# A change to a kernel

A Trainium2 kernel in Tile. Each change is traced through the code before it is run; then its result is given, and at the end why.

## The inputs

From the reference program:

~~~python
D_MODEL = 1024
BATCH = 1
SEQ = 1024
DEPTH = 1
DEC_BATCH = 8
DEC_SEQ = 1
PAST_LEN = 2048
PAGE_SIZE = 128
HEAD_DIM = 64
HEADS_PER_GROUP = 4
GROUPS = ((128, 1), (512, 4), (2048, 16))
N_GROUPS = len(GROUPS)
N_HEADS = HEADS_PER_GROUP * N_GROUPS
ATTN_WIDTH = N_HEADS * HEAD_DIM
ATTN_OUT_WIDTH = HEADS_PER_GROUP * HEAD_DIM
ROT_DIM = HEAD_DIM // 4
ROPE_THETA = 500000.0
C_CONV = D_MODEL
CONV_WIDTH = 31
D_FF = 2816
FFN_CONV_WIDTH = 3
EPS = 1e-6
NEG = -1e30
IN_WIDTH = 2 * C_CONV + 3 * ATTN_WIDTH + 2 * D_MODEL
SPLITS = (C_CONV, 2 * C_CONV, 2 * C_CONV + ATTN_WIDTH, 2 * C_CONV + 2 * ATTN_WIDTH,
          2 * C_CONV + 3 * ATTN_WIDTH, 2 * C_CONV + 3 * ATTN_WIDTH + D_MODEL)
kernel_name = 'hybrid_conformer_conv_dilated_swa_convffn_step'
_drawn_inputs = setup_inputs
def setup_inputs(seed: int = 0) -> dict:
    key = jax.random.key(seed)
    ks = iter(jax.random.split(key, 32))
    def nrm(shape, scale):
        return scale * jax.random.normal(next(ks), shape, jnp.float32)
    L = DEPTH
    w0, w1, w2 = GROUPS[0][0], GROUPS[1][0], GROUPS[2][0]
    kvs = lambda w: (L, DEC_BATCH, min(w, PAST_LEN), HEADS_PER_GROUP, HEAD_DIM)
    return {
        'x_prompt': nrm((BATCH, SEQ, D_MODEL), 1.0),
        'x_sample': nrm((DEC_BATCH, DEC_SEQ, D_MODEL), 1.0),
        'state_conv': nrm((L, DEC_BATCH, CONV_WIDTH - 1, C_CONV), 0.5),
        'cache_k_w128': nrm(kvs(w0), 1.0),
        'cache_v_w128': nrm(kvs(w0), 1.0),
        'cache_k_w512': nrm(kvs(w1), 1.0),
        'cache_v_w512': nrm(kvs(w1), 1.0),
        'cache_k_w2048': nrm(kvs(w2), 1.0),
        'cache_v_w2048': nrm(kvs(w2), 1.0),
        'state_ffn_conv': nrm((L, DEC_BATCH, FFN_CONV_WIDTH - 1, 2 * D_FF), 1.0),
        'g_mix': 1.0 + nrm((L, D_MODEL), 0.05),
        'w_in': nrm((L, D_MODEL, IN_WIDTH), D_MODEL ** -0.5),
        'w_dw': nrm((L, CONV_WIDTH, C_CONV), CONV_WIDTH ** -0.5),
        'b_dw': nrm((L, C_CONV), 0.02),
        'ln_g': 1.0 + nrm((L, C_CONV), 0.05),
        'ln_b': nrm((L, C_CONV), 0.02),
        'w_conv_out': nrm((L, C_CONV, D_MODEL), C_CONV ** -0.5),
        'w_attn_out': nrm((L, ATTN_OUT_WIDTH, D_MODEL), ATTN_OUT_WIDTH ** -0.5),
        'w_out': nrm((L, D_MODEL, D_MODEL), D_MODEL ** -0.5),
        'g_ffn': 1.0 + nrm((L, D_MODEL), 0.05),
        'w_up': nrm((L, D_MODEL, 2 * D_FF), D_MODEL ** -0.5),
        'w_fdw': nrm((L, FFN_CONV_WIDTH, 2 * D_FF), FFN_CONV_WIDTH ** -0.5),
        'b_fdw': nrm((L, 2 * D_FF), 0.02),
        'w_down': nrm((L, D_FF, D_MODEL), D_FF ** -0.5),
        'g_final': 1.0 + nrm((D_MODEL,), 0.05),
    }
def setup_inputs(seed=0):
    import zlib
    import numpy as np
    out = dict(_drawn_inputs(seed))
    spreads = {}
    factors = {'b_dw': 4.141, 'ln_g': 2.758, 'ln_b': 8.0, 'b_fdw': 4.031}
    for name, (base, spread) in spreads.items():
        noise = np.random.default_rng([zlib.crc32(name.encode()), seed]).standard_normal(out[name].shape)
        drawn = base * np.exp(spread * noise) if base else spread * noise
        out[name] = __import__('jax').numpy.asarray(drawn.astype(out[name].dtype))
    for name, factor in factors.items():
        out[name] = (out[name] * factor).astype(out[name].dtype)
    return out
~~~

## The kernel

This version passes the check below. Parts that the changes do not touch are left out, as marked.

~~~python
from collections import deque
from contextlib import ExitStack
import numpy as np
import concourse.bass as bass
import concourse.tile as tile
from concourse import mybir
from concourse._compat import with_exitstack
F32 = mybir.dt.float32
F32R = mybir.dt.float32r
AF = mybir.ActivationFunctionType
ALU = mybir.AluOpType
AX = mybir.AxisListType
P = 128
# ... lines 14 to 17 left out
NC3 = 3
CW = T // NC3
KB = DM // P
DFF = 2816
NPAIR = DFF // P
# ... lines 23 to 32 left out
EARLY = 300
GAPS = (4, 3, 2)
LAG = 1
PACE = 3
POOLK = (0, 1, 2, 3)
TURNS = ((0, 0, 0, 1, 1, 1), (2, 2, 2, 2, 2, 3))
LD = 9
RATES = (2.6, 2)
R5 = 2.5
RA = (2.5, 2.5, 3, 3)
OMAJOR = 2
B_RATE = 1
# ... lines 45 to 51 stand in the diff
class Queue:
    def __init__(self, engine, tie):
        self.engine, self.tie, self.held, self.last = engine, tie, False, None
    def __getattr__(self, name):
        op = getattr(self.engine, name)
        def issue(*args, **kwargs):
            ins = op(*args, **kwargs)
            if self.held:
                self.tie(self.last, ins)
                self.last = ins
            return ins
        return issue
@with_exitstack
def trunk_step(ctx: ExitStack, tc: tile.TileContext, A: dict):
    nc = tc.nc
    PS = bass.MemoryType.PSUM
    DR = bass.MemoryType.DRAM
    const = ctx.enter_context(tc.tile_pool(name="const", bufs=1))
    wp = ctx.enter_context(tc.tile_pool(name="wp", bufs=2))
    blk = ctx.enter_context(tc.tile_pool(name="blk", bufs=NSLOT))
    small = ctx.enter_context(tc.tile_pool(name="small", bufs=2))
    dram = ctx.enter_context(tc.tile_pool(name="dram", bufs=1, space=DR))
    psb = [tc.alloc_tile_pool(name="psa", bufs=1, space=PS)]
    ph = [tc.alloc_tile_pool(name="ph0", bufs=2)]
    def scratch(name, tag, w=4 * P):
        return ph[0].tile([P, w], F32, tag=tag, name=name)
# ... lines 78 to 80 left out
    def bank(name, tag="mm"):
        return psb[0].tile([P, 512], F32, tag=tag, name=name, bufs=psn[0][tag])
    def two_banks(name):
        return psb[0].tile([P, 2, 512], F32, tag="s", name=name, bufs=1)
    def wide(name):
        return psb[0].tile([P, NC3, 512], F32, tag="wide", name=name, bufs=2)
    def half_wide(name):
        return psb[0].tile([P, 512], F32, tag="wide", name=name, bufs=2)
    def v3(ap):
        return ap.rearrange("p (a b) -> p a b", a=NC3)
    later, second, third, taps = deque(), deque(), deque(), deque()
# ... lines 92 to 101 left out
    def pump():
        for _ in range(1 + len(later) // LD):
            advance(later)
        for _ in range(B_RATE):
            advance(second)
# ... lines 107 to 112 left out
    def drain():
        while later or second or third or taps:
# ... lines 115 to 123 left out
    pace = [PACE]
    anchor = [None]
    def after(first, then):
        if first is not None:
            tc.add_manual_dep(
                then.ins, first.ins.name,
# ... lines 130 to 132 left out
    def ready(first, then):
        tc.add_manual_dep(
            then.ins, first.ins.name,
            mybir.DependencyInfo(mybir.DependencyClass.Sync, mybir.DependencyReason.DATA),
            reason="together",
        )
# ... lines 139 to 142 left out
    def fetch_w(src, name):
        n = src.shape[-1]
        raw = wp.tile([P, 1024], F32, tag="raw", name=f"raw_{name}")[:, :n]
        return raw, nc.sync.dma_start(raw, src)
    def w_tiles(name):
        return [wp.tile([P, 1024], F32R, tag=n, name=f"{n}_{name}", bufs=WB) for n in ("hi", "lo")]
    def split_w(raw, name, extra=False):
        if extra:
            hi, lo = (slot(f"{n}_{name}", F32R, 1024) for n in ("hi", "lo"))
        else:
            hi, lo = (t[:, :raw.shape[-1]] for t in w_tiles(name))
# ... lines 154 to 159 stand in the diff
        w = split_w(raw, name, extra)
        paced(d)
        return w
    def paced(d):
        n_weights[0] += 1
        if n_weights[0] % pace[0] == 0 and cache_jobs:
            dst, s = cache_jobs.pop(0)
            after(d, nc.sync.dma_start(dst, s))
    def product(ps, w, off, xh, xl, c, ks=None, late=False, behind=None):
        n = len(xh)
        sl = cs(c) if isinstance(c, int) else c
        m = sl.stop - sl.start
        ks = ks or range(n)
        passes = [(k, i) for k in ks for i in range(3)]
        if late:
            passes = [(k, i) for k in ks for i in range(2)] + [(k, 2) for k in ks]
        for k, i in passes:
            wk = w[i // 2][:, (off + k) * P:(off + k + 1) * P]
            xk = (xl if i == 1 else xh)[k][:, sl]
            ins = nc.tensor.matmul(ps[:, :m], wk, xk, start=(k == 0 and i == 0), stop=(k == n - 1 and i == 2))
            after(behind, ins)
        return ins
    def mm_blocks(jobs, xh, xl):
        for c in range(NC3):
            for w, off, name, evac in jobs:
                ps = bank(f"{name}_{c}")
                product(ps, w, off, xh, xl, c)
                evac(c, ps[:, :CW])
                pump()
    def mm_wide(jobs, xh, xl, order):
        tiles = [wide(name) for _, _, name, _ in jobs]
        for j, c in order:
            w, off, _, evac = jobs[j]
            product(tiles[j][:, c, :], w, off, xh, xl, c)
            if c == NC3 - 1:
                evac(tiles[j][:, :, :CW])
    ONE = ((0, 0), (0, 1), (0, 2))
    def split(src, hi, lo):
        act.activation(hi, src, AF.Copy)
        dve.tensor_tensor(out=lo, in0=src, in1=hi.bitcast(F32), op=ALU.subtract)
# ... lines 200 to 210 left out
        ps = bank(f"tm_{name}", "t")
# ... lines 212 to 214 left out
    def group_starts(*groups):
        return [c * CW + off for c in groups for off in TOFF]
    def rsqrt(ps, tmp):
        y, r, u = tmp
        act.activation(y, ps, AF.Sqrt, bias=eps_col)
        dve.reciprocal(r, y)
        dve.scalar_tensor_tensor(u, r, -0.5, r, ALU.mult, ALU.mult)
        dve.scalar_tensor_tensor(y, ps, EPS, u, ALU.add, ALU.mult)
        dve.scalar_tensor_tensor(r, y, 1.5, r, ALU.add, ALU.mult)
# ... lines 224 to 227 left out
    def spread(r, name, behind=None, n=CW, d=None, tag="s"):
        offs = offsets(n)
        m = len(offs)
        d = (scratch(f"diag_{name}", "sm", m * P) if d is None else d).rearrange("p (a b) -> p a b", a=m)
        dve.tensor_tensor(
# ... lines 233 to 235 left out
            op=ALU.mult,
        )
        ps = bank(f"sp_{name}", tag)
        for j, off in enumerate(offs):
            after(behind, nc.tensor.matmul(ps[:, off:off + P], onesm, d[:, j, :], start=True, stop=True))
        return ps[:, :n]
    def add_square(s, x, sl, first, name):
# ... lines 243 to 261 left out
    w_in = A["w_in"]
# ... lines 263 to 270 left out
    hh = [slot(f"hh{k}", F32R) for k in range(KB)]
    hl = [slot(f"hl{k}", F32R) for k in range(KB)]
    first_w, x_rows = [], []
    def load_rows(c):
        for off in TOFF:
# ... lines 276 to 306 left out
    def first_rows(c):
        for i in range(3 * c, 3 * c + 3):
            sq = scratch(f"sq_n1{i}", "ca", T)
            act.activation(sq[:, :DM], x_rows[i], AF.Square, scale=DM ** -0.5, accum_out=x_sum[:, i:i + 1])
        ps = spread(token_rstd(x_sum[:, 3 * c:3 * c + 3], f"n1{c}"), f"n1{c}", end[c])
        return lambda: act.activation(rows1[:, cs(c)], ps, AF.Copy)
    def first_evac(blocks, c):
        for i in blocks:
            dve.tensor_tensor(out=first_out[i][:, cs(c)], in0=pss[c, i][:, :CW], in1=rows1[:, cs(c)], op=ALU.mult)
    def rescale(c):
        rms_rows(xs, c, rows1[:, cs(c)], G_MIX, hh, hl, "n1")
    R1, R2 = (0, 1, 2), (3, 4)
    hold(True)
    hi0 = wp.tile([P, 1024], F32R, tag="hi", name="hi_ag0", bufs=WB)
    lo0 = wp.tile([P, 1024], F32R, tag="lo", name="lo_ag0", bufs=WB)
    act.activation(hi0[:, PARTS[0]], raw0[:, PARTS[0]], AF.Copy)
# ... lines 323 to 325 left out
    dve.tensor_tensor(out=lo0, in0=raw0, in1=hi0.bitcast(F32), op=ALU.subtract)
    ws = [(hi0, lo0), split_w(first_w[0], "al0"), split_w(first_w[1], "ag1")]
# ... lines 328 to 344 left out
    ws += [split_w(first_w[2], "al1"), split_w(first_w[3], "ag2")]
# ... lines 346 to 349 left out
    anchor[0] = dve.tensor_tensor(out=first_out[1], in0=first_out[1], in1=first_out[0], op=ALU.mult)
    hold(False)
    for c in range(NC3):
# ... lines 353 to 355 left out
    nc.vector.tensor_tensor(out=first_out[3], in0=first_out[3], in1=first_out[2], op=ALU.mult)
# ... lines 357 to 363 left out
    def history():
        for i in range(2):
# ... lines 366 to 368 left out
            for k in range(4):
                nc.vector.tensor_tensor(out=t[:, k], in0=t[:, k],
                                        in1=wdw[:, 4 * i + k, 0:30].unsqueeze(1).broadcast_to([P, NS, 30]), op=ALU.mult)
                if k % 2:
                    yield
            nc.vector.tensor_reduce(out=hsum[:, 4 * i:4 * i + 4, :], in_=t, op=ALU.add, axis=AX.X)
            yield
    def rows_copy(dst, src, b0, b1, lead, part=(0, 1)):
        s = src[b0:b1, lead:].rearrange("b (p f) -> p b f", p=P)
        d = dst[b0:b1].rearrange("b (p f) -> p b f", p=P)
        n = s.shape[-1] // part[1]
        f = slice(part[0] * n, (part[0] + 1) * n)
        return d[:, :, f], s[:, :, f]
    for w in WINS:
        step, parts = {128: (8, 1), 512: (2, 1), 2048: (1, 2)}[w]
        for kv in "kv":
            for b in range(0, NS, step):
                for part in range(parts):
                    cache_jobs.append(rows_copy(A[f"o_{kv}{w}"], A[f"cache_{kv}{w}"], b, b + step, 256, (part, parts)))
    cache_jobs.append(rows_copy(A["o_convs"], A["state_conv"], 0, NS, DM))
    cache_jobs.append(rows_copy(A["o_ffns"], A["state_ffn"], 0, NS, 2 * DFF))
    u_dram = [dram.tile([P, T], F32, name=f"u_dram{k}") for k in range(KB)]
# ... lines 391 to 397 stand in the diff
        def ev_gate(c, ps):
            nc.scalar.activation(sg[:, cs(c)], ps, AF.Sigmoid)
        def ev_lin(c, ps):
            anchor[0] = nc.vector.tensor_tensor(out=u[:, cs(c)], in0=ps, in1=sg[:, cs(c)], op=ALU.mult)
        def store():
            nc.gpsimd.dma_start(u_dram[j], u)
            nc.gpsimd.dma_start(A["o_u"][j], u[:, SEQ - 30:T])
        return ev_gate, ev_lin, store
    def conv_wide(j):
# ... lines 407 to 410 left out
        nc.gpsimd.tensor_scalar(acc[:, :SEQ], u[:, :SEQ], w[:, 30:31], pv[:, B_DW, j:j + 1], ALU.mult, ALU.add)
        yield
        for d in range(1, 31):
            after(anchor[0], nc.vector.scalar_tensor_tensor(
                acc[:, d:SEQ], u[:, :SEQ - d], w[:, 30 - d:31 - d], acc[:, d:SEQ], ALU.mult, ALU.add))
            yield
        r = small.tile([P, NS], F32, tag="hr", name=f"hr{j}")
        nc.vector.scalar_tensor_tensor(r, u[:, SEQ:T], w[:, 30:31], hsum[:, j, :], ALU.mult, ALU.add)
        nc.vector.tensor_scalar(acc[:, SEQ:T], r, pv[:, B_DW, j:j + 1], None, ALU.add)
        if j == 0:
            nc.scalar.activation(c_sum, acc, AF.Copy)
        else:
            nc.vector.tensor_tensor(out=c_sum, in0=c_sum, in1=acc, op=ALU.add)
        nc.gpsimd.dma_start(c_dram[j], acc)
    glus = [glu(0, *first_out[:2]), glu(1, *first_out[2:4]), glu(2, first_out[4])]
    for j in range(KB):
        if j > 2:
            glus.append(glu(j))
# ... lines 429 to 431 left out
        if j == 0:
            taps.append(history())
            rate[0] = RATES[0]
        glus[j][2]()
        taps.append(conv_wide(j))
# ... lines 437 to 444 left out
    def rope(t, g, name):
        p = slot(f"{name}p")
        nc.vector.stream_shuffle(p, t, [i ^ 8 for i in range(32)])
        nc.vector.tensor_tensor(out=t, in0=t, in1=rope_c, op=ALU.mult)
        nc.vector.tensor_tensor(out=p, in0=p, in1=rope_s, op=ALU.mult)
        if g == 0:
            nc.vector.tensor_tensor(out=t, in0=t, in1=p, op=ALU.add)
            return t
        r = slot(f"{name}r")
        nc.vector.tensor_tensor(out=major(r, g), in0=perm(t, g), in1=perm(p, g), op=ALU.add)
        nc.vector.tensor_tensor(out=r[:, SEQ:T], in0=t[:, SEQ:T], in1=p[:, SEQ:T], op=ALU.add)
        return r
    def copy_to(t, scale):
        def ev(c, ps):
            nc.scalar.activation(t[:, cs(c)], ps, AF.Copy, scale=scale)
        return ev
# ... lines 461 to 472 left out
    def attention_unit(g, p):
# ... lines 474 to 489 left out
        ot = slot(f"ot{b}", F32, 8 * OW).rearrange("p (i c) -> p i c", c=OW)
        def values():
            ps = two_banks(f"vtr{b}")
            for i in range(8):
                nc.tensor.transpose(ps[:, i // 4, i % 4 * P:(i % 4 + 1) * P], vt[:, i * P:(i + 1) * P], ident)
            nc.scalar.activation(v, ps.rearrange("p h (i c) -> p (h i) c", c=P), AF.Copy)
# ... lines 496 to 503 stand in the diff
            mx = ot[:, i, 2 * HALF:2 * HALF + 2]
            den = ot[:, i, 2 * HALF + 2:2 * HALF + 4]
            sps = two_banks(f"s{b}{i}")
            for h in range(2):
                hs = slice(h * HALF, (h + 1) * HALF)
                after(run[0], nc.tensor.matmul(sps[:, h, :nk], q[hs, i * P:(i + 1) * P], k[hs, k0:k0 + nk],
                                               start=True, stop=True))
            for products in extra:
                products(sps[:2 * NS, 0, 2 * P:3 * P + 1])
            extra.clear()
            for h in range(2):
                nc.vector.tensor_tensor_reduce(
                    out=sm[:, h, :nk], in0=sps[:, h, :nk], in1=mask, scale=1.0, scalar=-3e38,
                    op0=ALU.add, op1=ALU.max, accum_out=mx[:, h:h + 1])
            nm = small.tile([P, 2], F32, tag="nm", name=f"nm{b}{i}")
            anchor[0] = nc.vector.tensor_scalar(nm, mx, -1.0, None, ALU.mult)
            probs[i] = scratch(f"pr{b}{i}", "pr").rearrange("p (h k) -> p h k", h=2)
# ... lines 521 to 527 stand in the diff
                for kb in range(nk // P):
                    o = h * nk + kb * P
                    ins = nc.tensor.transpose(tps[:, o:o + P], probs[i][:, h, kb * P:(kb + 1) * P], ident)
                    ready(exps[i], ins)
                    after(run[0], ins)
# ... lines 533 to 558 stand in the diff
            elif g == 1:
                nc.gpsimd.dma_start(
                    o_dram[g][p].rearrange("(b j r) c -> j r b c", j=P, r=4),
                    ot.rearrange("p (r b) c -> p r b c", b=2))
            else:
                dst = o_dram[g][p].rearrange("(m t a) c -> a m t c", m=HALF, a=2)
                for a in range(2):
                    nc.gpsimd.dma_start(dst[a], ot[a * HALF:(a + 1) * HALF])
        def sample_scores():
# ... lines 568 to 570 left out
            qb = small.tile([P, 2 * NS * (NS + 1)], F32, tag="qb", name=f"qb{b}", bufs=1)
            nc.gpsimd.memset(qb, 0.0)
            qv = qb[:, :NS * (2 * NS + 1)].rearrange("p (b x) -> p b x", x=2 * NS + 1)
            for h in range(2):
                hs = slice(h * HALF, (h + 1) * HALF)
                nc.vector.tensor_copy(qv[hs, :, h * NS:h * NS + 1], q[hs, SEQ:T].unsqueeze(2))
            def products(sps):
                for i in range(NS):
                    nc.tensor.matmul(sps, qb[:, i * 2 * NS:(i + 1) * 2 * NS], kc[:, i, :],
                                     start=(i == 0), stop=(i == NS - 1))
                sc = small.tile([2 * NS, P + 1], F32, tag="sc", name=f"sc{b}", bufs=1)
# ... lines 582 to 594 stand in the diff
        oT_l = slot(f"oTl{p}", F32R)
        oh.append(oT_h)
        ol.append(oT_l)
        parts = []
        for g in range(3):
            o2 = slot(f"o2{g}{p}", F32, 8 * OW).rearrange("p (i c) -> p i c", c=OW)
            nc.gpsimd.dma_start(o2, o_dram[g][p].rearrange("(i t) c -> t i c", t=P))
            parts.append(o2)
# ... lines 603 to 606 left out
        st = small.tile([P, 8, 8, 2], F32, tag="cmb", name=f"cmb{p}", bufs=1)
        mxs = [o[:, :, 2 * HALF:2 * HALF + 2] for o in parts]
        dens = [o[:, :, 2 * HALF + 2:2 * HALF + 4] for o in parts]
        m, f, den, t = st[:, 0], [st[:, 1 + g] for g in range(3)], st[:, 4], st[:, 5]
        after(anchor[0], nc.vector.tensor_tensor(out=m, in0=mxs[0], in1=mxs[1], op=ALU.max))
        nc.vector.tensor_tensor(out=m, in0=m, in1=mxs[2], op=ALU.max)
        for g in range(3):
            nc.vector.tensor_tensor(out=f[g], in0=mxs[g], in1=m, op=ALU.subtract)
# ... lines 615 to 619 left out
        nc.vector.tensor_tensor(out=den, in0=f[0], in1=dens[0], op=ALU.mult)
        for g in (1, 2):
            nc.vector.tensor_tensor(out=t, in0=f[g], in1=dens[g], op=ALU.mult)
            nc.vector.tensor_tensor(out=den, in0=den, in1=t, op=ALU.add)
# ... lines 624 to 626 left out
        for g in range(3):
            nc.vector.tensor_tensor(out=f[g], in0=f[g], in1=den, op=ALU.mult)
            o = parts[g][:, :, :2 * HALF].rearrange("p i (h d) -> p i h d", h=2)
            nc.vector.tensor_tensor(out=o, in0=o, in1=f[g].unsqueeze(3).broadcast_to([P, 8, 2, HALF]), op=ALU.mult)
            os_.append(parts[g][:, :, :2 * HALF])
            yield
        nc.vector.tensor_tensor(out=os_[0], in0=os_[0], in1=os_[1], op=ALU.add)
        nc.vector.tensor_tensor(out=os_[0], in0=os_[0], in1=os_[2], op=ALU.add)
        nc.vector.reciprocal(sst[:, 2:3], sst[:, 1:2])
        nc.vector.tensor_scalar(ssp, ssp, sst[:, 2:3], None, ALU.mult)
# ... lines 637 to 640 left out
        ps = two_banks(f"otr{p}")
# ... lines 642 to 645 left out
        third.append(sample_out(p))
    def sample_out(p):
# ... lines 648 to 650 left out
        for g in range(3):
# ... lines 652 to 654 left out
            for h in range(2):
                nc.gpsimd.dma_start(pb[h * HALF:(h + 1) * HALF], pp_dram[p][h, g].partition_broadcast(HALF))
            yield
            for i in range(NS):
                nc.vector.tensor_tensor_reduce(
                    out=pb[:, i, :], in0=pb[:, i, :], in1=vc[:, i, :], scale=1.0, scalar=0.0,
                    op0=ALU.mult, op1=ALU.add, accum_out=acc[:, g, i:i + 1])
            yield
        nc.vector.tensor_tensor(out=acc[:, 3], in0=acc[:, 0], in1=acc[:, 1], op=ALU.add)
        nc.vector.tensor_tensor(out=acc[:, 3], in0=acc[:, 3], in1=acc[:, 2], op=ALU.add)
        split(acc[:, 3], oh[p][:, SEQ:T], ol[p][:, SEQ:T])
    c_norm = []
    def layer_norm():
# ... lines 668 to 670 left out
        for c in ALL:
            ps = bank(f"lm{c}", "sto"[c])
            nc.tensor.matmul(ps[:, :CW], onesm, c_sum[:, cs(c)], start=True, stop=True)
            nc.scalar.activation(mub[:, cs(c)], ps[:, :CW], AF.Copy, scale=1.0 / DM)
        yield
        vs = scratch("vs", "ln", T)
        for k in range(KB):
            d = slot(f"cn{k}")
            c_norm.append(d)
            nc.gpsimd.dma_start(d, c_dram[k])
            nc.vector.tensor_tensor(out=d, in0=d, in1=mub, op=ALU.subtract)
# ... lines 682 to 690 left out
        for c in ALL:
            nc.scalar.activation(rb[:, cs(c)], spread(rl[:, 3 * c:3 * c + 3], f"lv{c}", tag="sto"[c]), AF.Copy)
        yield
        for k in range(KB):
            d = c_norm[k]
            nc.vector.tensor_tensor(out=d, in0=d, in1=rb, op=ALU.mult)
            if k % 2:
                yield
    rate[0] = RATES[1]
# ... lines 700 to 707 stand in the diff
    sb_dram = [dram.tile([P, T], F32, name=f"sb_dram{k}") for k in range(KB)]
    last_sig = [None]
    def sig_to(t):
        def ev(c, ps):
            last_sig[0] = nc.scalar.activation(t[:, cs(c)], ps, AF.Sigmoid)
        return ev
    def times(t):
        def ev(c, ps):
            nc.vector.tensor_tensor(out=t[:, cs(c)], in0=ps, in1=t[:, cs(c)], op=ALU.mult)
        return ev
# ... lines 718 to 733 left out
    def swish(k):
        d = c_norm[k]
        after(last_sig[0], nc.scalar.activation(d, d, AF.Silu, scale=pv[:, LN_G, k:k + 1], bias=pv[:, LN_B, k:k + 1]))
        sh.append(slot(f"sh{k}", F32R))
        last_sig[0] = nc.scalar.activation(sh[k], d, AF.Copy)
    def rest(k):
        sl_.append(slot(f"sl{k}", F32R))
        nc.vector.tensor_tensor(out=sl_[k], in0=c_norm[k], in1=sh[k].bitcast(F32), op=ALU.subtract)
    order = (6, 7, 4, 5, 0, 1, 2, 3)
    wat = {}
    for i in range(-2, KB):
# ... lines 745 to 752 left out
        if jj not in wat:
            wat[jj] = load_w(A["w_attn"][:, jj * 1024:(jj + 1) * 1024], f"wat{jj}")
        mm_blocks([(wat[jj], (j % 4) * 2, f"ob{j}", times(sbs[j]))], oh, ol)
# ... lines 756 to 761 left out
    ph[0].release()
    ph[0] = tc.alloc_tile_pool(name="ph1", bufs=1)
    mh, ml = [], []
    for j in range(KB):
# ... lines 766 to 770 left out
        a, b = slot(f"mh{j}", F32R), slot(f"ml{j}", F32R)
        def merge(sl, sa=sa, mb=mb, a=a, b=b):
            nc.vector.tensor_tensor(out=mb[:, sl], in0=mb[:, sl], in1=sa[:, sl], op=ALU.add)
            split(mb[:, sl], a[:, sl], b[:, sl])
        def gate(c, ps, ev=times(sa), merge=merge):
            ev(c, ps)
            merge(cs(c))
        last_one = j == KB - 1
        mm_blocks([(load_w(A["w_conv_out"][j], f"wco{j}"), 0, f"oa{j}", gate if last_one else times(sa))], sh, sl_)
        if not last_one:
            merge(slice(0, T))
        mh.append(a)
        ml.append(b)
# ... lines 784 to 790 left out
    for r in range(2):
        nc.vector.tensor_tensor(out=fst[:, :, r, :], in0=fst[:, :, r, :],
                                in1=wfd[:, :, r:r + 1].broadcast_to(shp), op=ALU.mult)
    nc.vector.tensor_tensor(out=fpre, in0=fst[:, :, 0, :], in1=fst[:, :, 1, :], op=ALU.add)
    nc.vector.tensor_tensor(out=fpre, in0=fpre, in1=bfd.unsqueeze(2).broadcast_to(shp), op=ALU.add)
    psb[0].release()
    psn[0] = PSB
    psb[0] = tc.alloc_tile_pool(name="psc", bufs=1, space=PS, reuse_waits="tile")
# ... lines 799 to 801 left out
    def add_to(t):
        def ev(ps):
            nc.vector.tensor_tensor(out=v3(t), in0=ps, in1=v3(t), op=ALU.add)
        return ev
    s2 = slot("s2")
    def out_job(j):
        nc.sync.dma_start(x1[j], x_in[j])
        return load_w(A["w_out"][j], f"wo{j}"), 0, f"xo{j}", add_to(x1[j])
    END = range(KB - 3, KB)
    for j in range(KB - 3):
        mm_wide([out_job(j)], mh, ml, ONE)
        nc.gpsimd.dma_start(x1_dram[j], x1[j])
        for c in ALL:
            add_square(s2, x1[j], cs(c), j == 0, f"n2{j}{c}")
    last = [out_job(j) for j in END]
# ... lines 817 to 838 stand in the diff
        nc.scalar.activation(acc, z, AF.Identity, scale=wfd[:, o, 2:3], bias=bfd[:, o:o + 1])
        for d, r in ((1, 1), (2, 0)):
            b = acc[:, d:SEQ]
            nc.vector.scalar_tensor_tensor(b, z[:, :SEQ - d], wfd[:, o, r:r + 1], b, ALU.mult, ALU.add)
        nc.vector.scalar_tensor_tensor(acc[:, SEQ:], z[:, SEQ:], wfd[:, o, 2:3], fpre[:, o, :], ALU.mult, ALU.add)
        nc.vector.tensor_copy(zt[:, o, :], z[:, SEQ - 2:])
        return acc
    def gated(j, ga, va):
        nc.scalar.activation(ga, ga, AF.Silu)
        nc.vector.tensor_tensor(out=va, in0=va, in1=ga, op=ALU.mult)
        nc.gpsimd.dma_start(g_dram[j], va)
    plain = [(0, "ug0"), (NPAIR, "uv0"), (1, "ug1"), (NPAIR + 1, "uv1")]
    ws = [w_first] + [load_w(A["w_up"][i], plain[i][1]) for i in (1, 2)]
    zs = [big(f"{name}z") for _, name in plain]
# ... lines 853 to 859 stand in the diff
    t5 = [slot(f"t5f{i}") for i in range(2)]
    T2, T7, T4 = [], [], []
    with tc.high_priority(2 * EARLY):
        for i in range(4):
            b11, b12 = half(x1[i], 0), half(x1[i], 1)
            b21, b22 = half(x1[i + 4], 0), half(x1[i + 4], 1)
            f7, f2, f4 = (ph[0].tile([P, HT], F32, tag=n, name=f"{n}t{i}") for n in ("s1", "s2", "s4"))
            nc.vector.tensor_tensor(out=f7, in0=b22, in1=b12, op=ALU.subtract)
            nc.vector.scalar_tensor_tensor(f2, f7, -1.0, b11, ALU.mult, ALU.subtract)
            nc.vector.scalar_tensor_tensor(f4, f2, -1.0, b21, ALU.mult, ALU.subtract)
            nc.vector.tensor_tensor(out=half(t5[i // 2], i % 2), in0=b11, in1=b12, op=ALU.subtract)
            for f, to, n in ((f2, T2, "t2"), (f7, T7, "t7"), (f4, T4, "t4")):
                t = slot(f"{n}{i}", F32R)
                split(f, half(t, 0), half(t, 1))
                to.append(t)
    def ev_plain(ps):
        nc.scalar.activation(v3(zs[3]), ps, AF.Copy)
    mm_wide([(load_w(A["w_up"][3], "uv1"), 0, "uv1", ev_plain)], h2h, h2l, ONE)
    for i in range(4):
        split(half(t5[i // 2], i % 2), half(h2h[i], 1), half(h2l[i], 1))
# ... lines 880 to 883 left out
    B11 = [half(h2h[i], 0) for i in range(4)], [half(h2l[i], 0) for i in range(4)]
    B21 = [half(h2h[i + 4], 0) for i in range(4)], [half(h2l[i + 4], 0) for i in range(4)]
    B22 = [half(h2h[i + 4], 1) for i in range(4)], [half(h2l[i + 4], 1) for i in range(4)]
    T5 = [half(h2h[i], 1) for i in range(4)], [half(h2l[i], 1) for i in range(4)]
    T2, T7, T4 = rows_of(T2), rows_of(T7), rows_of(T4)
    psb[0].release()
    psb[0] = tc.alloc_tile_pool(name="psu", bufs=1, space=PS, reuse_waits="tile")
    def pair_weights(j):
        src = A["w_ups"][j - PLAIN]
        sa = ph[0].tile([P, 1024], F32, tag="sa", name=f"sa{j}")
        paced(nc.sync.dma_start(sa, src[:, 512:1536]))
        nc.gpsimd.dma_start(sa, src[:, 1024:], accum_op=ALU.add)
        ra, d = fetch_w(src[:, :1024], f"ra{j}")
        w1 = split_w(ra, f"ra{j}")
        paced(d)
        sb = ph[0].tile([P, 1024], F32, tag="sb", name=f"sb{j}")
        w2, w3 = w_tiles(f"wb{j}"), w_tiles(f"wc{j}")
        s3, s1, s4, s2 = sa[:, :512], sa[:, 512:], sb[:, :512], sb[:, 512:]
        with tc.high_priority(EARLY):
            nc.vector.tensor_tensor(out=s2, in0=s1, in1=ra[:, 512:], op=ALU.add)
            nc.vector.tensor_tensor(out=s4, in0=s2, in1=ra[:, :512], op=ALU.add)
            for (hi, lo), parts in ((w2, (s1, s2)), (w3, (s4, s3))):
                for n, x in enumerate(parts):
# ... lines 907 to 917 stand in the diff
            for k in range(4):
                for i in range(3):
                    wk = w[i // 2][:, (off + k) * P:(off + k + 1) * P]
                    xk = (xl if i == 1 else xh)[k][:, s * SUB:(s + 1) * SUB]
                    nc.tensor.matmul(ps[:, s, :SUB], wk, xk, start=(first and k == 0 and i == 0),
                                     stop=(k == 3 and i == 2), skip_group_check=True)
    gh, gl = [None] * NPAIR, [None] * NPAIR
    def load_g(j):
# ... lines 926 to 928 left out
        gl[j] = slot(f"gl{j}", F32R) if j < CHUNKS[0][1] else ph[0].tile([P, T], F32R, tag="gl", name=f"gl{j}", bufs=7)
        split(g, gh[j], gl[j])
    def strassen_pair(j):
        w1, w2, w3, w4 = pair_weights(j)
        a, b, c = (psb[0].tile([P, 2, 512], F32, tag="q", name=f"q{n}{j}", bufs=4) for n in "abc")
        pa, pb, pc = (t[:, :, :SUB] for t in (a, b, c))
        s1, s2, s4 = (ph[0].tile([P, HT], F32, tag=n, name=f"{n}_{j}") for n in ("s1", "s2", "s4"))
        zg, zv = big(f"ug{j}z"), big(f"uv{j}z")
        first, last = j == PLAIN, j == NPAIR - 1
        c11, c12, c21, c22 = v2(half(zg, 0)), v2(half(zg, 1)), v2(half(zv, 0)), v2(half(zv, 1))
        def q3(new):
            strassen_product(c, w3, 0, B22, new)
        def q5():
            strassen_product(c, w2, 0, T5, True)
            nc.scalar.activation(v2(s4), pc, AF.Copy)
        def q7():
            strassen_product(b, w3, 4, T7, False)
            if last:
                nc.scalar.activation(c22, pb, AF.Copy, scale=-1.0)
            else:
                nc.vector.scalar_tensor_tensor(c22, pb, -1.0, v2(s4), ALU.mult, ALU.subtract)
        def q4():
            strassen_product(b, w4, 0, T4, False)
            nc.scalar.activation(c21, pb, AF.Copy, scale=-1.0)
        strassen_product(b, w1, 4, B11, True)
        nc.scalar.activation(v2(s1), pb, AF.Copy)
        strassen_product(a, w1, 0, B21, True)
        nc.vector.tensor_tensor(out=c11, in0=pa, in1=v2(s1), op=ALU.add)
        if first:
            q3(True)
            nc.scalar.activation(c12, pc, AF.Copy)
            c = psb[0].tile([P, 2, 512], F32, tag="q", name=f"qd{j}", bufs=4)
            pc = c[:, :, :SUB]
        strassen_product(b, w2, 4, T2, False)
        nc.scalar.activation(v2(s2), pb, AF.Copy)
        if first:
            nc.vector.tensor_tensor(out=c12, in0=c12, in1=v2(s2), op=ALU.add)
            strassen_product(c, w2, 0, T5, True)
            nc.scalar.activation(v2(s4), pc, AF.Copy)
            nc.vector.tensor_tensor(out=c12, in0=c12, in1=v2(s4), op=ALU.add)
            q7()
            q4()
        elif last:
            q7()
# ... lines 973 to 982 stand in the diff
            q3(False)
            nc.vector.tensor_tensor(out=c12, in0=pc, in1=v2(s2), op=ALU.add)
            q4()
        if first:
            plain_conv(0)
            plain_conv(1)
        ga = narrow_conv(j, zg, slot(f"ug{j}c"))
        va = narrow_conv(NPAIR + j, zv, slot(f"uv{j}c"))
        gated(j, ga, va)
    def v2(ap):
        return ap.rearrange("p (a b) -> p a b", a=2)
    for j in range(PLAIN, NPAIR):
        if j == NPAIR - 2:
            pace[0] = 1000
        strassen_pair(j)
    nc.gpsimd.dma_start(A["o_zt"], zt)
    psb[0].release()
    psb[0] = ctx.enter_context(tc.tile_pool(name="psd", bufs=1, space=PS, reuse_waits="tile"))
    ph[0].release()
    ph[0] = ctx.enter_context(tc.tile_pool(name="ph2", bufs=2, reuse_waits="tile"))
    x1 = [None] * KB
    def load_x1(o):
        if o < KB and x1[o] is None:
            x1[o] = slot(f"xs{o}")
            nc.sync.dma_start(x1[o], x1_dram[o])
    def down_jobs(ci):
        a, b = CHUNKS[ci]
        nk = b - a
        per = max(1, 8 // nk)
        for oo in range(KB // per):
            n = per * nk * P
            w = load_w(A["w_down"][:, a * DM + oo * n:a * DM + oo * n + n], f"wd{ci}{oo}")
            for o in range(oo * per, oo * per + per):
                load_x1(o)
                yield w, (o % per) * nk, f"dn{ci}{o}", add_to(x1[o])
                load_x1(o + 1)
    def down(ci):
        a, b = CHUNKS[ci]
        nxt = deque(range(*CHUNKS[ci + 1]))
        for i, job in enumerate(down_jobs(ci)):
# ... lines 1023 to 1029 stand in the diff
    a, b = CHUNKS[-1]
    jobs = list(down_jobs(len(CHUNKS) - 1))
    first, tiles = jobs[:2], [wide(f"dn_{i}") for i in range(2)]
    for ks in (range(b - a - 1), (b - a - 1,)):
        for i, (w, off, _, _) in enumerate(first):
            for c in ALL:
                product(tiles[i][:, c, :], w, off, gh[a:b], gl[a:b], c, ks)
    for o in range(OMAJOR):
        if o < 2:
            jobs[o][3](tiles[o][:, :, :CW])
        else:
            mm_wide([jobs[o]], gh[a:b], gl[a:b], ONE)
# ... lines 1042 to 1047 left out
    def last_block(o, c, ps):
        w, off, _, _ = jobs[o]
        sl = tokens(c)
        product(ps, w, off, gh[a:b], gl[a:b], sl)
        xk = x1[o][:, sl]
        evac = nc.vector.tensor_tensor(out=xk, in0=ps[:, :sl.stop - sl.start], in1=xk, op=ALU.add)
        q = s3q[:, :sl.stop - sl.start]
        nc.scalar.activation(q, xk, AF.Square)
        nc.vector.tensor_tensor(out=s3[:, sl], in0=s3[:, sl], in1=q, op=ALU.add)
        for _ in range(min(len(todo), TURNS[c - 1][o - OMAJOR])):
            todo.popleft()(evac)
    def last_rows(c, k, behind):
        xk = x1[k][:, tokens(c)]
        if k in POOLK:
            nc.scalar.activation(xk, xk, AF.Copy, scale=pv[:, G_FIN, k:k + 1])
            nc.gpsimd.tensor_tensor(out=xk, in0=xk, in1=rows2[:, tokens(c)], op=ALU.mult)
        else:
            after(behind, nc.vector.scalar_tensor_tensor(
                xk, xk, pv[:, G_FIN, k:k + 1], rows2[:, tokens(c)], ALU.mult, ALU.mult))
# ... lines 1067 to 1070 left out
    for c in range(LAST):
# ... lines 1072 to 1076 left out
        nc.scalar.activation(rows2[:, tokens(c)], rps, AF.Copy)
        todo.extend(lambda behind, c=c, k=k: last_rows(c, k, behind) for k in range(KB))
    turned, yg = [], {}
    t0, n = FIN[LAST][0], FIN[LAST][1] - FIN[LAST][0]
    def scale_out(o):
        yg[o] = slot(f"yg{o}", F32, n)
        nc.scalar.activation(yg[o], x1[o][:, tokens(LAST)], AF.Copy, scale=pv[:, G_FIN, o:o + 1])
    def turn_out(o):
        for i, off in enumerate(offsets(n)):
            nc.tensor.transpose(turned[o // 4][:, i, o % 4 * P:(o % 4 + 1) * P], yg[o][:, off:off + P], ident)
    for o in range(OMAJOR):
        scale_out(o)
    for o in range(OMAJOR, KB):
# ... lines 1090 to 1092 left out
        if o == KB - 2:
            turned = [wide("turned0"), wide("turned1")]
# ... lines 1095 to 1100 left out
    for i, off in enumerate(offs):
        skip = max(offs[i - 1] + P - off, 0) if i else 0
        for h in range(2):
            y = slot(f"y{i}{h}", F32, 512)
            ps = turned[h][:, i, :]
            if h:
                nc.scalar.activation(y, ps, AF.Copy, scale=r[:, i:i + 1])
            else:
                nc.vector.tensor_scalar(y, ps, r[:, i:i + 1], None, ALU.mult)
            nc.sync.dma_start(A["o_yt"][off + skip:off + P, h * 512:h * 512 + 512], y[skip:])
# ... lines 1111 to 1149 left out
def _layout(i):
# ... lines 1151 to 1165 left out
    a["w_in"] = _tiles(i["w_in"][0])
# ... lines 1167 to 1173 left out
    wd = i["w_down"][0].reshape(NPAIR, P, KB, P)
# ... lines 1175 to 1210 left out
def kernel(**inputs):
# ... lines 1212 to 1216 left out
    for name, a in arrays.items():
        args[name] = nc.dram_tensor(name, a.shape, mybir.dt.from_np(a.dtype), kind="ExternalInput").ap()
    for name, shape in _OUTS.items():
        args[name] = nc.dram_tensor(name, shape, F32, kind="ExternalOutput").ap()
# ... lines 1221 to 1224 left out
~~~

## The check

Each version is built for the chip and then run in the instruction-level simulator with its race detector on. The run must end, and the outputs must be finite and agree with the reference within bounds. A version can fail by a data race, a semaphore race, a deadlock, NaN or inf, wrong values, a read of memory that it has not written, or a refusal by the build. The simulator fills memory that was never written with NaN and refuses most reads of bytes that still belong to an earlier tile. Tile gives a tile its slot at its first write; tiles of one tag take their slots in the order in which the code first writes them, while other ready work may be reordered; a deadlock over slots is found when the kernel is built.

## Change 1, to the kernel above

~~~diff
--- before.py
+++ after.py
@@ -45,7 +45,7 @@
 FIN = ((0, 440), (440, 776), (776, T))
 HALF = 64
 OW = 2 * HALF + 4
-CHUNKS = ((0, 4), (4, 11), (11, 18), (18, 22))
+CHUNKS = ((0, 2), (2, 6), (6, 12), (12, 18), (18, 22))
 HT = T // 2
 SUB = HT // 2
 PLAIN = 2
@@ -154,6 +154,15 @@
         with tc.high_priority(EARLY):
             act.activation(hi, raw, AF.Copy)
             dve.tensor_tensor(out=lo, in0=raw, in1=hi.bitcast(F32), op=ALU.subtract)
+        return hi, lo
+    def load_by_dma(src, name):
+        raw, d = fetch_w(src, name)
+        hi, lo = w_tiles(name)
+        with tc.high_priority(EARLY):
+            act.activation(hi, raw, AF.Copy)
+            act.activation(lo, raw, AF.Copy, scale=-1.0)
+            nc.gpsimd.dma_start(lo, src, accum_op=ALU.add)
+        paced(d)
         return hi, lo
     def load_w(src, name, extra=False):
         raw, d = fetch_w(src, name)
@@ -391,7 +400,7 @@
     c_sum = scratch("c_sum", "ln", T)
     c_dram = [dram.tile([P, T], F32, name=f"c_dram{k}") for k in range(KB)]
     def in_jobs(*jobs):
-        mm_blocks([(load_w(w_in[o], name), 0, name, ev) for o, name, ev in jobs], hh, hl)
+        mm_blocks([(load_by_dma(w_in[o], name), 0, name, ev) for o, name, ev in jobs], hh, hl)
     def glu(j, sg=None, u=None):
         sg = sg or slot(f"sg{j}")
         u = u or slot(f"u{j}")
@@ -496,8 +505,8 @@
         def keys(i):
             prev = (g == 0 and i > 0) or (g == 1 and i % 2 == 1)
             return (2 * P if prev else P), ((i - 1) * P if prev else i * P), prev
-        probs, turned, exps, extra, run = {}, {}, {}, [], [None]
-        def scores(i):
+        probs, turned, exps = {}, {}, {}
+        def scores(i, run, extra):
             nk, k0, prev = keys(i)
             mask = mask_d if g == 2 else (mask_b if prev else mask_b[:, P:])
             sm = scratch(f"sm{b}{i}", "sm").rearrange("p (h k) -> p h k", h=2)
@@ -521,7 +530,7 @@
             for h in range(2):
                 exps[i] = nc.scalar.activation(probs[i][:, h, :nk], sm[:, h, :nk], AF.Exp, bias=nm[:, h:h + 1],
                                                accum_out=den[:, h:h + 1])
-        def turn(i):
+        def turn(i, run):
             nk = keys(i)[0]
             tps = bank(f"pt{b}{i}", "t")
             for h in range(2):
@@ -533,26 +542,19 @@
             run[0] = ins
             turned[i] = scratch(f"pk{b}{i}", "pk")
             nc.scalar.activation(turned[i][:, :2 * nk], tps[:, :2 * nk], AF.Copy)
-        def weigh(i):
+        def weigh(i, run, gate):
             nk, k0, _ = keys(i)
             ops = bank(f"o{b}{i}", "o")
             for h in range(2):
                 for kb in range(nk // P):
                     o = h * nk + kb * P
-                    ins = nc.tensor.matmul(ops[:, h * HALF:(h + 1) * HALF], turned[i][:, o:o + P],
-                                           v[:, k0 // P + kb, h * HALF:(h + 1) * HALF],
-                                           start=(kb == 0), stop=(kb == nk // P - 1))
-                    if i + 1 in exps:
-                        ready(exps[i + 1], ins)
-                    run[0] = ins
+                    run[0] = nc.tensor.matmul(ops[:, h * HALF:(h + 1) * HALF], turned[i][:, o:o + P],
+                                              v[:, k0 // P + kb, h * HALF:(h + 1) * HALF],
+                                              start=(kb == 0), stop=(kb == nk // P - 1))
+                    if gate is not None:
+                        ready(gate, run[0])
             nc.scalar.activation(ot[:, i, :2 * HALF], ops[:, :2 * HALF], AF.Copy)
-        def step(t):
-            if 0 <= t - 2:
-                weigh(t - 2)
-            if 0 <= t - 1 < 8:
-                turn(t - 1)
-            if t < 8:
-                scores(t)
+        parts = {"scores": scores, "turn": turn, "weigh": weigh, "exps": exps}
         def store():
             if g == 0:
                 nc.gpsimd.dma_start(o_dram[g][p].rearrange("(i t) c -> t i c", t=P), ot)
@@ -582,13 +584,32 @@
                 nc.vector.tensor_copy(sc, sps)
                 nc.gpsimd.dma_start(ss_dram[p][:, g, :], sc)
             return products
-        later.extend([lambda: None] * (3 if b == 0 else 0))
+        later.extend([lambda: None] * (3 if not units else 0))
         later.append(values)
-        for t in range(10):
-            later.append(lambda t=t: step(t))
-            if t == 1:
+        units.append((parts, store))
+        for i in range(8):
+            later.append(lambda n=8 * len(units) - 8 + i: step(n))
+            if i == 1:
                 later.append(lambda: later.insert(3, lambda products=sample_scores(): extra.append(products)))
-        later.append(store)
+    units, extra = [], []
+    STEPS = 6 * 8
+    def step(n):
+        run, gate = [None], None
+        part = lambda m: (units[m // 8][0], m % 8)
+        if 0 <= n - 2 < STEPS:
+            u, i = part(n - 2)
+            gate = u["exps"][i]
+        if 0 <= n - 3:
+            u, i = part(n - 3)
+            u["weigh"](i, run, gate)
+            if i == 7:
+                units[(n - 3) // 8][1]()
+        if 0 <= n - 2 < STEPS:
+            u, i = part(n - 2)
+            u["turn"](i, run)
+        if n < STEPS:
+            u, i = part(n)
+            u["scores"](i, run, extra)
     oh, ol = [], []
     def combine(p):
         oT_h = slot(f"oTh{p}", F32R)
@@ -700,8 +721,11 @@
     for p, g in ((0, 0), (1, 0), (0, 1), (1, 1), (0, 2), (1, 2)):
         rate[0] = R5 if (p, g) == (1, 2) else RATES[1]
         attention_unit(g, p)
-        if g == 2:
-            later.append(lambda p=p: second.append(combine(p)))
+        if g == 2 and p == 0:
+            later.insert(len(later) - 5, lambda: second.append(combine(0)))
+    for n in range(STEPS, STEPS + 3):
+        later.append(lambda n=n: step(n))
+    later.append(lambda: second.append(combine(1)))
     later.append(lambda: second.append(layer_norm()))
     sa_dram = [dram.tile([P, T], F32, name=f"sa_dram{k}") for k in range(KB)]
     mb_dram = [dram.tile([P, T], F32, name=f"mb_dram{k}") for k in range(KB)]
@@ -817,22 +841,30 @@
     w_first = load_w(A["w_up"][0], "ug0", True)
     h2h, h2l = mh, ml
     rows2 = slot("rows2")
-    for c in range(NC3):
+    last_xo = [None]
+    def residual(c):
         ps = wide(f"xo_{c}")
         for i, j in enumerate(END):
             w, off, _, _ = last[i]
-            last_xo = product(ps[:, i, :], w, off, mh, ml, c)
+            last_xo[0] = product(ps[:, i, :], w, off, mh, ml, c)
             nc.vector.tensor_tensor(out=x1[j][:, cs(c)], in0=ps[:, i, :CW], in1=x1[j][:, cs(c)], op=ALU.add)
             nc.gpsimd.dma_start(x1_dram[j][:, cs(c)], x1[j][:, cs(c)])
             add_square(s2, x1[j], cs(c), False, f"n2{j}{c}")
         r = token_rstd(token_mean(s2, group_starts(c), f"n2{c}"), f"n2{c}")
         nc.scalar.activation(rows2[:, cs(c)], spread(r, f"n2{c}"), AF.Copy)
+    def normed(c):
         for k in range(KB + 1):
             if k < KB:
                 xk = x1[k][:, cs(c)]
                 nc.vector.scalar_tensor_tensor(xk, xk, pv[:, G_FFN, k:k + 1], rows2[:, cs(c)], ALU.mult, ALU.mult)
             if k:
                 split(x1[k - 1][:, cs(c)], h2h[k - 1][:, cs(c)], h2l[k - 1][:, cs(c)])
+    residual(0)
+    residual(1)
+    normed(0)
+    residual(2)
+    normed(1)
+    normed(2)
     def big(name):
         return ph[0].tile([P, T], F32, tag="z", name=name, bufs=ZB)
     def narrow_conv(o, z, acc):
@@ -853,7 +885,7 @@
     for c in range(NC3):
         ps = wide(f"up_{c}")
         for i in range(3):
-            product(ps[:, i, :], ws[i], 0, h2h, h2l, c, behind=last_xo)
+            product(ps[:, i, :], ws[i], 0, h2h, h2l, c, behind=last_xo[0])
             nc.scalar.activation(zs[i][:, cs(c)], ps[:, i, :CW], AF.Copy)
     def half(t, n):
         return t[:, n * HT:(n + 1) * HT]
@@ -907,11 +939,9 @@
                     a, b = hi[:, n * 512:n * 512 + 512], lo[:, n * 512:n * 512 + 512]
                     nc.scalar.activation(a, x, AF.Copy)
                     nc.vector.tensor_tensor(out=b, in0=x, in1=a.bitcast(F32), op=ALU.subtract)
-        w4 = [t[:, :512] for t in w_tiles(f"wd{j}")]
-        nc.gpsimd.dma_start(w4[0], src[:, 1536:])
-        nc.scalar.activation(w4[1], w4[0].bitcast(F32), AF.Copy, scale=-1.0)
-        nc.gpsimd.dma_start(w4[1], src[:, 1536:], accum_op=ALU.add)
-        return w1, w2, w3, w4
+        rd = ph[0].tile([P, 512], F32, tag="sd", name=f"rd{j}")
+        nc.sync.dma_start(rd, src[:, 1536:])
+        return w1, w2, w3, split_w(rd, f"wd{j}")
     def strassen_product(ps, w, off, x, first):
         xh, xl = x
         for s in range(2):
@@ -973,10 +1003,13 @@
             for i in range(CHUNKS[0][1]):
                 load_g(i)
             q4()
-            q5()
-            nc.vector.tensor_tensor(out=c22, in0=c22, in1=v2(s4), op=ALU.subtract)
-            q3(False)
+            strassen_product(c, w2, 0, T5, True)
+            nc.vector.tensor_tensor(out=c22, in0=c22, in1=pc, op=ALU.subtract)
             nc.vector.tensor_tensor(out=c12, in0=pc, in1=v2(s2), op=ALU.add)
+            c = psb[0].tile([P, 2, 512], F32, tag="q", name=f"qd{j}", bufs=4)
+            pc = c[:, :, :SUB]
+            q3(True)
+            nc.vector.tensor_tensor(out=c12, in0=pc, in1=c12, op=ALU.add)
         else:
             q5()
             q7()
@@ -1023,7 +1056,8 @@
             mm_wide([job], gh[a:b], gl[a:b], ONE)
             if i and nxt:
                 load_g(nxt.popleft())
-        pace[0] = 1
+        if ci:
+            pace[0] = 1
     for ci in range(len(CHUNKS) - 1):
         down(ci)
     s3 = slot("s3")
~~~

### Trace

1. Inventory, in diff order.
   - `CHUNKS` becomes five pieces: sizes 2, 4, 6, 6, 4.
   - New `load_by_dma`: tags `raw`, `hi`, `lo`, one ScalarE negation, one accumulating gpsimd DMA into `lo`; `in_jobs` uses it.
   - `attention_unit`: `run` and `extra` become arguments; `weigh` takes `gate`; the per-unit `step` goes; `units` and a global `step(n)` arrive, with `store` called from it.
   - The loop over (p, g): `combine(0)` is put in by `later.insert(len(later) - 5, ...)`, three tail steps are added, `combine(1)` follows.
   - The residual loop splits into `residual` and `normed`; `last_xo` becomes a list.
   - `pair_weights`: the fourth weight goes through a new tile `sd` and `split_w`.
   - The last Strassen pair gets a fourth `q` tile; `pace[0] = 1` becomes conditional.

2. `CHUNKS`. `per = max(1, 8 // nk)` gives 4, 2, 1, 1, 2, so `n` = 1024, 1024, 768, 768, 1024 columns, inside the 1024-wide `raw`. `KB // per` is 2, 4, 8, 8, 4, so all eight outputs are covered. The pieces are contiguous from 0 to 22, and the last is still (18, 22), which the tail uses. `load_g` puts j < 2 in slots and the rest in `gl` with 7 buffers, against a largest piece of 6. How `_layout` orders `w_down` is left out.

3. `load_by_dma`. Does `lo` end as src minus hi? `act.activation(lo, raw, AF.Copy, scale=-1.0)` writes the rounded negative, and the DMA adds `src`, giving src - hi. Accumulation and the cast to float32r both need the gpsimd queue, as the Trainium skill states under "DMA: Bandwidth & Descriptors", and the line is `nc.gpsimd.dma_start`. The matmul that reads `lo` comes later in code, so Tile orders it behind the DMA. The removed fourth-weight code used the same pair of instructions. Legal and right in value.

4. Names in the attention part. `units`, `extra` and `STEPS` are bound in `trunk_step` after the `def` of `attention_unit` but before the loop that calls it, so the closures resolve. `parts` in `attention_unit` is its own local. The lambda index `8 * len(units) - 8 + i` is taken after `units.append`, so unit 0 gives 0 to 7 and unit 5 gives 40 to 47.

5. `step(n)` by hand. n = 0, 1: scores only. n = 2: turn 0, scores 2. n = 3: weigh 0 with gate `exps` of 1, turn 1, scores 3. Middle, n = 10: weigh 7 of unit 0 with gate part(8), which is unit 1 index 0 and was scored at step 8; then `i == 7`, so unit 0 is stored; turn 8; scores 10. Last, n = 50: weigh 47, gate None because 48 is not below `STEPS`, store of unit 5. `pr` has two buffers: step n turns n-2 before scoring n, so of the `probs` tiles n-2 and n-1 are the only live ones. `pk` likewise. The rotation holds.

6. The consequence of step 5: unit u is stored at step 8u + 10, inside the next unit's run of lambdas. Unit 4 is therefore stored at n = 42. Which unit is number 4? The order is (0,0), (1,0), (0,1), (1,1), (0,2), (1,2) as (p, g), so unit 4 is p = 0, g = 2, and it fills `o_dram[2][0]`.

7. When does `combine(0)` enter? The test `if g == 2 and p == 0` holds right after `attention_unit(2, 0)` has appended unit 4. The tail of `later` is then: values, step 32, step 33, the sample lambda, step 34, 35, 36, 37, 38, 39. Position `len(later) - 5` is in front of step 35. So the lambda runs after step 34, whose `n - 3` is 31: that stores unit 3 (p = 1, g = 1), not unit 4.

8. Can `combine(0)` be held back until step 42? The lambda does `second.append(combine(0))`, and each `pump` also runs `for _ in range(B_RATE): advance(second)`. In the printed lines `second` receives only the two combines and `layer_norm`, both others later. The first advance runs the body from its head: slots `oTh0`, `oTl0`, then, with no yield printed before it, `nc.gpsimd.dma_start(o2, o_dram[g][p]...)` for g = 0, 1, 2. Steps 40 to 42 enter `later` only when `attention_unit(2, 1)` has finished its own jobs, whose pumps are the ones draining steps 32 to 37. The read of `o_dram[2][0]` is thus emitted before its only writer.

9. Does Tile repair this? Dependencies follow the order in which accesses are traced. The read comes first and no earlier write of `o_dram[2][0]` exists, so there is nothing to wait on; the later store of unit 4 merely becomes a write after that read. The DRAM tile was never written when the DMA takes it.

10. The sample path has the same fault. The sample lambda puts its product at index 3 of what remains (step 34, the combine lambda, step 35), so it lands in front of step 36. `ss_dram[0][:, 2, :]` is written in step 36, after `combine(0)` has started. Where `combine` reads `ss_dram` is left out, so this stays secondary.

11. Could slots bite first? v and ot of unit u now live through the next unit's projections, and the gate at step 8u + 10 hangs on that unit's first scores. `NSLOT` and the remaining slot users are left out, so no total can be formed.

12. Residual split. `h2h` is `mh`; `normed(0)` writes columns of c = 0 while `residual(2)` reads columns of c = 2, and both earlier reads of c = 0 are done in code order. `rows2` of each c is written by its `residual` before its `normed`. Disjoint columns close this one.

13. Fourth weight: `split_w(rd, ...)` slices `hi` and `lo` to 512, and offset 0 with k up to 3 needs exactly 512. `sd` adds 2 KiB per buffer in a pool with `bufs=1`.

14. Last pair: a, b, c and `qd` are four `q` tiles for `bufs=4`. c12 = q5 + s2, then + q3; c22 = -q7 - q5. The sums equal the former ones, with one PSUM input per VectorE instruction.

15. Weighing. The arithmetic hunks hold. The insertion in step 7 is certain on every schedule: `combine(0)` loads `o_dram[2][0]` eight steps before step 42 stores it. The forecast is a read of memory never written, with NaN downstream as the less likely label, or a refusal by the build of a tile read before any write.

Verdict before the run: it reads memory that it has not written, or goes out of bounds (chance of passing: 4 in 100).

### Result

The version produced NaN or inf.

~~~text
NonfiniteError: o_dram20_1899 has 135168 nan elements, 100%
~~~

## Trying a fix

Steps 6 to 9 found this: `o_dram20_1899` is `o_dram[2][0]`, and its 135168 elements are all of its 1024 by 132 rows, unstored when `combine(0)` loads them. The repair must queue `combine(0)` behind step 42; after the last unit, `len(later) - 5` is exactly that place.

~~~diff
--- before.py
+++ after.py
@@ -722,5 +722,5 @@
         rate[0] = R5 if (p, g) == (1, 2) else RATES[1]
         attention_unit(g, p)
-        if g == 2 and p == 0:
+        if g == 2 and p == 1:
             later.insert(len(later) - 5, lambda: second.append(combine(0)))
     for n in range(STEPS, STEPS + 3):
~~~

With unit 5 queued, the fifth job from the end is step 43, so step 42 stores unit 4 before `combine(0)` loads it. Its sample scores come in step 37. The failing version got past the build, so slots fitted once; a later combine may still lengthen slot lifetimes or finish too late for the reader of `oh`. A fault in the feed-forward part could also have been hidden, though its arithmetic recounts well. Chance of passing: 80 in 100.

The patched version passed the check.

The pass confirms that queuing `combine(0)` behind step 42 cures the fault: the load now follows its store in traced order. The patched version was not run on a chip. `combine(0)` no longer starts in front of step 35, and no other part of the change is given up. `combine(1)` already stood behind step 50. The forecast's worries about slots and a late `oh` rested on left-out lines; neither failure appeared.

## Why change 1 failed

Tile orders accesses to a DRAM tile as they are traced, so a load traced before the only store waits on nothing, and the store waits on the load. The NaN comes from the check's fill.

In the starting kernel each unit appended its own `store` to `later`, and the lambda that queues `combine(p)` was appended after it.

The result on a chip would be wrong too (not run): by the code nothing orders the store before the load, so `combine(0)` would merge whatever that DRAM held.

The trace in hindsight. Steps 6 to 9 decided it, and they hold; step 7 placed the insertion. Step 15 has the fault right but the label wrong: it called NaN the less likely outcome, and NaN is what the run reported, so the verdict's label missed too.

The run reached the simulator, which closes the doubt in step 15 about a build refusal, and step 11's slot doubt as far as building goes; the pass of the patched version closes it for that version. Step 8 relied on `advance` and on the projection jobs of `attention_unit`, which are left out, and the message bears it out.

Step 10's second fault rested on left-out reads of `ss_dram`. In the patched version unit 4's sample product is appended after step 36 and written in step 37, and `combine(0)` is queued only after step 42, so that order is right as well.

To carry over. When a per-unit job list becomes one global pipeline that delays each unit's store, recompute the step at which every store is traced and check that each reader of that DRAM tile is traced after it, above all readers placed by a fixed list offset.
